# A change to a kernel

A Trainium2 kernel in raw Bass. Each change is traced through the code before it is run; then its result is given, and at the end why.

## The inputs

From the reference program:

~~~python
D_MODEL = 1024
BATCH = 1
SEQ = 1024
DEPTH = 1
CHUNK = 64
N_META = 16
Q_BLOCK = 128
NEG_INF = -1e30
RMS_EPS = 1e-6
ROPE_BASE = 10000.0
MLA_HEADS = 8
MLA_Q_LORA = 256
MLA_KV_LORA = 128
MLA_NOPE = 64
MLA_ROPE = 32
MLA_V = 64
DSA_HEADS = 8
DSA_HEAD_DIM = 64
IDX_HEADS = 8
IDX_DIM = 64
K_SEL_MAX = 256
REL_BUCKETS = 32
REL_MAX_DIST = 128
N_GROUPS = 4
EXPERTS_PER_GROUP = 8
N_EXPERTS = N_GROUPS * EXPERTS_PER_GROUP
TOP_K_EXPERTS = 2
D_EXPERT = 256
MOE_BLOCK = 128
IN_SPLITS = (
    MLA_Q_LORA,
    MLA_KV_LORA,
    MLA_ROPE,
    DSA_HEADS * DSA_HEAD_DIM,
    DSA_HEADS * DSA_HEAD_DIM,
    DSA_HEADS * DSA_HEAD_DIM,
    IDX_HEADS * IDX_DIM,
    IDX_DIM,
    IDX_HEADS,
    D_MODEL,
    D_MODEL,
)
IN_COLS = (MLA_Q_LORA + MLA_KV_LORA + MLA_ROPE + 3 * DSA_HEADS * DSA_HEAD_DIM
           + IDX_HEADS * IDX_DIM + IDX_DIM + IDX_HEADS + 2 * D_MODEL)
kernel_name = "hybrid_mla_dsa_hmoe_chunk_causal"
_drawn_inputs = setup_inputs
def setup_inputs(seed: int = 0) -> dict:
    key = jax.random.key(seed)
    ks = jax.random.split(key, 24)
    f32 = jnp.float32
    nrm = lambda k, shape, fan: jax.random.normal(k, shape, f32) * (fan ** -0.5)
    gain = lambda k, shape: 1.0 + 0.05 * jax.random.normal(k, shape, f32)
    H_A_OUT = MLA_HEADS * MLA_V
    H_B_OUT = DSA_HEADS * DSA_HEAD_DIM
    return {
        "x": jax.random.normal(ks[0], (BATCH, SEQ, D_MODEL), f32),
        "meta_tokens": jax.random.normal(ks[1], (N_META, D_MODEL), f32),
        "norm_mix_g": gain(ks[2], (DEPTH, D_MODEL)),
        "w_in": nrm(ks[3], (DEPTH, D_MODEL, IN_COLS), D_MODEL),
        "mla_cq_norm_g": gain(ks[4], (DEPTH, MLA_Q_LORA)),
        "mla_ckv_norm_g": gain(ks[5], (DEPTH, MLA_KV_LORA)),
        "w_mla_uq": nrm(ks[6], (DEPTH, MLA_Q_LORA, MLA_HEADS * (MLA_NOPE + MLA_ROPE)), MLA_Q_LORA),
        "w_mla_ukv": nrm(ks[7], (DEPTH, MLA_KV_LORA, MLA_HEADS * (MLA_NOPE + MLA_V)), MLA_KV_LORA),
        "w_branch_a": nrm(ks[8], (DEPTH, H_A_OUT, D_MODEL), H_A_OUT),
        "w_branch_b": nrm(ks[9], (DEPTH, H_B_OUT, D_MODEL), H_B_OUT),
        "w_out": nrm(ks[10], (DEPTH, D_MODEL, D_MODEL), D_MODEL),
        "rel_bias": 0.5 * jax.random.normal(ks[11], (REL_BUCKETS, DSA_HEADS), f32),
        "norm_ffn_g": gain(ks[12], (DEPTH, D_MODEL)),
        "w_router_group": nrm(ks[13], (DEPTH, D_MODEL, N_GROUPS), D_MODEL),
        "b_router_group": 0.01 * jax.random.normal(ks[14], (DEPTH, N_GROUPS), f32),
        "w_router_expert": nrm(ks[15], (DEPTH, D_MODEL, N_EXPERTS), D_MODEL),
        "b_router_expert": 0.01 * jax.random.normal(ks[16], (DEPTH, N_EXPERTS), f32),
        "w_exp_gate": nrm(ks[17], (DEPTH, N_EXPERTS, D_MODEL, D_EXPERT), D_MODEL),
        "w_exp_up": nrm(ks[18], (DEPTH, N_EXPERTS, D_MODEL, D_EXPERT), D_MODEL),
        "w_exp_down": nrm(ks[19], (DEPTH, N_EXPERTS, D_EXPERT, D_MODEL), D_EXPERT),
        "norm_final_g": gain(ks[20], (D_MODEL,)),
    }
def setup_inputs(seed=0):
    import zlib
    import numpy as np
    out = dict(_drawn_inputs(seed))
    spreads = {}
    factors = {'mla_cq_norm_g': 3.721,
     'mla_ckv_norm_g': 3.914,
     'b_router_group': 13.826,
     'b_router_expert': 13.754,
     'rel_bias': 3.605}
    for name, (base, spread) in spreads.items():
        noise = np.random.default_rng([zlib.crc32(name.encode()), seed]).standard_normal(out[name].shape)
        drawn = base * np.exp(spread * noise) if base else spread * noise
        out[name] = __import__('jax').numpy.asarray(drawn.astype(out[name].dtype))
    for name, factor in factors.items():
        out[name] = (out[name] * factor).astype(out[name].dtype)
    return out
~~~

## The kernel

This version passes the check below. Parts that the changes do not touch are left out, as marked.

~~~python
from contextlib import ExitStack
import numpy as np
import concourse.bass as bass
from concourse import mybir
ALU = mybir.AluOpType
ACT = mybir.ActivationFunctionType
AX = mybir.AxisListType
F32 = mybir.dt.float32
F32R = mybir.dt.float32r
BF16 = mybir.dt.bfloat16
I32 = mybir.dt.int32
P = 128
D = 1024
T = 1024
META = 16
L = META + T
KT = D // P
NB = T // P
EPS = 1e-6
NEG = -1e30
QL, KVL, ROPE, NOPE, VD = 256, 128, 32, 64, 64
H = 8
HD = 64
QKD = NOPE + ROPE
KSEL = 256
NG, EPG, NE, FE = 4, 8, 32, 256
BUCKETS, MAXD = 32, 128
C_LR, C_QB, C_KB, C_VB, C_QI, C_KI, C_WI, C_GA, C_GB = 0, 416, 928, 1440, 1952, 2464, 2528, 2536, 3560
LR = QL + KVL + ROPE
WID = [META + P * (i + 1) for i in range(NB)]
OFF = [sum(WID[:i]) for i in range(NB + 1)]
THIRD = [(0, 347), (347, 694), (694, L)]
# ... lines 33 to 50 left out
    for at, table in ((K_COS, np.cos(ang)), (K_SIN, np.sin(ang))):
# ... lines 52 to 64 left out
def hybrid_layer(nc, a, out):
    ctx = ExitStack()
    with ctx:
        base = (nc.sbuf_base if isinstance(nc.sbuf_base, int) else nc.sbuf_base()) + 31 & ~31
        def at(name, shape, dt, off):
            return nc.alloc_sbuf_tensor_at(name, shape, dt, offset=base + off)
        in_use = []
        def sem(name):
            in_use.append(nc.alloc_semaphore(name=name))
            return in_use[-1]
# ... lines 75 to 90 left out
        ps = ctx.enter_context(nc.psum_tensor("ps", [P, 8, 512], F32))
        flat = ps[:, :, :].rearrange("p b n -> p (b n)")
        gates_d = dram("gates_d", (2 * KT, P, T), F32)
        rel_d = dram("rel_d", (H, P, REL), F32)
        qb_d = dram("qb_d", (4, P, T), F32)
        kb_d = dram("kb_d", (4, P, L), F32)
        vb_d = dram("vb_d", (L, H * HD), F32)
# ... lines 98 to 100 left out
        def keep(name, cols, dt=F32):
            size = (cols * (2 if dt == BF16 else 4) + 31) & ~31
            t = at(name, [P, cols], dt, small[0])
            small[0] += size
            assert small[0] <= R_H
            return t
        R_H, R_Q, R_K, R_V = 12288, 12288 + 33280, 12288 + 33280 + 32768, 12288 + 2 * 33280 + 32768
        R_M = R_V + 18432
        R_S = R_M + 9472
        R_W = R_S + 18944
        R_X = R_W + 33280
# ... lines 112 to 116 left out
        onesb = keep("onesb", P, BF16)
        gmix = keep("gmix", KT)
        gcq = keep("gcq", 2)
        gckv = keep("gckv", 1)
        nhalf = keep("nhalf", 18)
        ss = keep("ss", 18)
        var = keep("var", 18)
        rstd = keep("rstd", 18)
        wi = keep("wi", H * NB)
        cnt = keep("cnt", NB)
        cand = keep("cand", NB, I32)
        rej = keep("rej", NB, I32)
        bitf = keep("bitf", 1)
# ... lines 130 to 137 stand in the diff
        ident = con[:, K_ID:K_ID + P]
        hT = at("hT", [P, KT, L], F32, R_H)
        QTa = at("QTa", [P, H, T], F32, R_Q)
        KTa = at("KTa", [P, H, L], F32, R_K)
        Va = at("Va", [P, 9, H * VD], F32, R_V)
        mask = at("mask", [P, OFF[NB]], BF16, R_M)
        score = at("score", [P, OFF[NB]], F32, R_S)
        wslot = [at(f"wslot{k}", [P, KT, 512], F32, R_W + 16384 * k) for k in range(2)]
        block = nc.Block
        xb = [at(f"xb{k}", [P, D], F32, R_K + 4096 * k) for k in range(4)]
        xn = [at(f"xn{k}", [P, D], F32, R_Q + 8192 + 4096 * k) for k in range(2)]
        sqj = at("sqj", [P, D], F32, R_Q + 16384)
# ... lines 150 to 152 left out
        s_con, s_gain, s_x, s_sq, s_nh, s_var, s_rstd, s_xn, s_tr, s_hT, s_cb = map(
            sem, ["s_con", "s_gain", "s_x", "s_sq", "s_nh", "s_var", "s_rstd", "s_xn", "s_tr", "s_hT", "s_cb"])
        s_wqi, s_wki, s_rel, s_relp, s_relc, s_reld = map(
            sem, ["s_wqi", "s_wki", "s_rel", "s_relp", "s_relc", "s_reld"])
        s_xs = [s_x] + [sem(f"s_x{k}") for k in range(1, 4)]
# ... lines 158 to 160 left out
        with block() as blk:
            @blk.sync
            def _(sp):
                for b in range(9):
                    if b >= 4:
                        sp.wait_ge(s_xn, b - 3)
                    src = a["x"][0, P * b:P * (b + 1), :] if b < NB else a["meta_tokens"]
                    sp.dma_start(xb[b % 4][0:rows[b], :], src).then_inc(s_xs[b % 4], 16)
# ... lines 169 to 182 left out
                sp.dma_start(rel_d, relf[:, :].unsqueeze(1).to_broadcast([H, P, REL])).then_inc(s_reld, 16)
            @blk.scalar
            def _(act):
                for b in range(9):
# ... lines 187 to 189 left out
                    act.activation(sqj[0:rows[b], :], xb[b % 4][0:rows[b], :], ACT.Square,
                                   accum_out=ss[0:rows[b], b:b + 1]).then_inc(s_sq, 1)
                act.wait_ge(s_relp, 3)
                act.copy(relf[:, :], flat[0:H, 4 * 512:4 * 512 + REL]).then_inc(s_relc, 1)
# ... lines 194 to 206 left out
            def _(dve):
                def evac(b):
                    r = rows[b]
                    for half in range(2):
                        dve.wait_ge(s_tr, 2 * b + half + 1)
                        src = ps[:, (2 * b + half) % 4, :].rearrange("p (k n) -> p k n", k=4)[:, :, 0:r]
# ... lines 213 to 217 left out
                dve.tensor_copy(identb[:, :], ident).then_inc(s_cb, 1)
# ... lines 219 to 271 left out
            def _(sp):
                sp.wait_ge(s_ij, 8)
                sp.dma_start(g_raw[0][:, :, :], w_in[:, :, piece_col[0]:piece_col[0] + 256]).then_inc(s_gws[0], 16)
                sp.wait_ge(s_ij, 11)
                sp.dma_start(g_raw[1][:, :, :], w_in[:, :, piece_col[1]:piece_col[1] + 256]).then_inc(s_gws[1], 16)
                sp.wait_ge(s_reld, 16)
# ... lines 278 to 371 left out
        one = at("one", [P, L], F32, R_X + 8320)
# ... lines 373 to 379 left out
        first = 1
# ... lines 381 to 496 left out
            def _(pool):
                for k in range(4, KT):
                    rest_rows(pool, k, s_hp)
                pool.wait_ge(s_wl, 1)
                for p in range(1, NP):
                    rest(pool, p)
# ... lines 503 to 564 left out
        with block() as blk:
# ... lines 566 to 655 left out
            def _(act):
                for b in range(9):
                    r = rows[b]
                    act.wait_ge(s_lr, b + 1)
                    bank = ps[0:r, b % 2, :]
                    if b:
                        act.wait_ge(s_lsq, 2 * b)
                    if b < NB:
                        act.activation(lrj[0:r, 0:QL], bank[:, 0:QL], ACT.Square,
                                       accum_out=ss[0:r, 2 * b:2 * b + 1]).then_inc(s_lsq, 1)
                    else:
                        act.copy(ss[0:r, 2 * b:2 * b + 1], con[0:r, 0:1]).then_inc(s_lsq, 1)
                    act.activation(lrj[0:r, QL:QL + KVL], bank[:, QL:QL + KVL], ACT.Square,
                                   accum_out=ss[0:r, 2 * b + 1:2 * b + 2]).then_inc(s_lsq, 1)
# ... lines 670 to 672 left out
                for b in range(NB):
                    act.wait_ge(s_qt, b + 1)
                    src = ps[0:QKD, 2 * (b % 2), :].rearrange("p (h n) -> p h n", h=4)
                    act.mul(QTa[0:QKD, 0:4, P * b:P * (b + 1)], src, scale_a).then_inc(s_qea, 1)
# ... lines 677 to 690 left out
            def _(dve):
                chain = [0]
                def link(ins):
                    chain[0] += 1
                    ins.then_inc(s_lc, 1)
# ... lines 696 to 700 left out
                def latents_out(b):
                    r = rows[b]
                    dve.wait_ge(s_lt, b + 1)
                    bank = ps[:, 2 + b % 2, :]
# ... lines 705 to 718 left out
                for b in range(9):
# ... lines 720 to 723 left out
                    bank = ps[0:r, b % 2, :]
# ... lines 725 to 730 left out
                    kr = bank[:, QL + KVL:LR]
# ... lines 732 to 739 left out
                for b in range(NB):
# ... lines 741 to 743 left out
                    o = (4 + 2 * (b % 2)) * 512
                    q = flat[:, o:o + H * QKD].rearrange("p (h c) -> p h c", h=H)
                    link(dve.tensor_copy(qtok[b % 2][:, :, 0:NOPE], q[:, :, 0:NOPE]))
                    c = cosv[:, b, :].unsqueeze(1).to_broadcast([P, H, 16])
                    s = sinv[:, b, :].unsqueeze(1).to_broadcast([P, H, 16])
                    t = [rtmp[:, k, :, :] for k in range(4)]
                    rotate(q[:, :, 64:80], q[:, :, 80:96], qtok[b % 2][:, :, 64:80],
                           qtok[b % 2][:, :, 80:96], c, s, t)
                    linked()
                    dve.sem_inc(s_qn, 1)
                    if b >= 1:
                        q_out(dve, b - 1)
# ... lines 756 to 971 stand in the diff
                pool.wait_ge(s_wb, 32)
        recycle()
        wo = [at(f"wo{k}", [P, KT, 512], F32, (R_V, R_W + 16384)[k]) for k in range(2)]
        wo_rest = [at(f"wo_rest{k}", [P, KT, 512], F32R, (R_V, R_W + 16384)[k]) for k in range(2)]
        wo_lead = [at(f"wo_lead{k}", [P, KT, (512, 256, 256)[k]], F32R, (R_K, R_M, R_S)[k]) for k in range(3)]
        wo_part = [(0, 0, 512), (1, 0, 256), (1, 256, 512)]
        s_ow, s_ol = sem("s_ow"), sem("s_ol")
        def wo_leading(act, n):
            half, lo, hi = wo_part[n]
            act.copy(wo_lead[n][:, :, :], wo[half][:, :, lo:hi]).then_inc(s_ow, 1)
        def wo_remainder(dve, n):
            half, lo, hi = wo_part[n]
            dve.wait_ge(s_ow, n + 1)
            dve.tensor_tensor(wo_rest[half][:, :, lo:hi], wo[half][:, :, lo:hi],
                              wo_lead[n][:, :, :].bitcast(F32), ALU.subtract).then_inc(s_ol, 1)
# ... lines 987 to 989 left out
        s_wo, s_gt, s_bp, s_y1, s_y2, s_y3 = map(
            sem, ["s_wo", "s_gt", "s_bp", "s_y1", "s_y2", "s_y3"])
        s_gts = [s_gt, sem("s_gt1")]
# ... lines 993 to 1019 left out
            def _(act):
                act.wait_ge(s_wo, 32)
                for n in range(2):
                    wo_leading(act, n)
# ... lines 1024 to 1039 left out
            def _(pool):
                for n in range(16):
                    m, part = n // 2, n % 2
                    pool.wait_ge(s_y1, n + 1)
                    pool.wait_ge(s_y2, n + 1)
                    pool.tensor_tensor(yT[:, m, 512 * part:512 * (part + 1)], ytmp[n % 2][:, 0, :],
                                       ytmp[n % 2][:, 1, :], ALU.add).then_inc(s_y3, 1)
# ... lines 1047 to 1053 left out
        s_yh, s_yl = sem("s_yh"), sem("s_yl")
        x2 = [at(f"x2{k}", [P, D], F32, R_W + 4096 * k) for k in range(2)]
        x2T = [at(f"x2T{k}", [P, KT, P], F32, R_W + 8192 + 4096 * k) for k in range(2)]
        s_gf, s_wr, s_xr, s_op, s_h1, s_s2, s_v2, s_r2, s_x2, s_xo, s_t2, s_t2a, s_t2d, s_rp, s_rl, s_rb = map(
            sem, ["s_gf", "s_wr", "s_xr", "s_op", "s_h1", "s_s2", "s_v2", "s_r2", "s_x2", "s_xo", "s_t2",
                  "s_t2a", "s_t2d", "s_rp", "s_rl", "s_rb"])
        s_xrs, s_xos = [s_xr, sem("s_xr1")], [s_xo, sem("s_xo1")]
        with block() as blk:
            @blk.sync
            def _(sp):
                sp.dma_start(gffn[:, :], a["norm_ffn_g"].to_broadcast([P, D])).then_inc(s_gf, 16)
# ... lines 1065 to 1069 left out
                sp.dma_start(rbias[:, 0:4], a["b_router_group"].to_broadcast([P, 4])).then_inc(s_rb, 16)
# ... lines 1071 to 1126 left out
                def turn(b):
                    act.wait_ge(s_t2, 2 * b + 1)
                    if b >= 2:
                        act.wait_ge(s_rp, b - 1)
                    act.copy(x2T[b % 2][:, 0:4, :], ps[:, 4, :].rearrange("p (k n) -> p k n", k=4)).then_inc(s_t2a, 1)
# ... lines 1132 to 1150 left out
            def _(pool):
                for b in range(NB):
                    pool.wait_ge(s_s2, b + 1)
                    pool.tensor_scalar(var[:, b:b + 1], ss[:, b:b + 1], 1.0 / D, EPS, ALU.mult,
                                       ALU.add).then_inc(s_v2, 1)
                    pool.wait_ge(s_v2, b + 1)
                    pool.tensor_tensor(rstd[:, b:b + 1], var[:, b:b + 1], nhalf[:, b:b + 1],
                                       ALU.pow).then_inc(s_r2, 1)
            @blk.vector
            def _(dve):
                def turn(b):
                    dve.wait_ge(s_t2, 2 * b + 2)
                    if b >= 2:
                        dve.wait_ge(s_rp, b - 1)
                    dve.tensor_copy(x2T[b % 2][:, 4:8, :],
                                    ps[:, 5, :].rearrange("p (k n) -> p k n", k=4)).then_inc(s_t2d, 1)
# ... lines 1167 to 1248 left out
    top = t("r_top", 2, NB)
    wgt = t("r_wgt", 2, NB)
    OH = t("r_OH", 2, NB, NE)
    both = t("r_both", NB, NE, dt=BF16)
# ... lines 1253 to 1261 left out
    e_of, p_of, b_of, q_of, s_of, blk_of = (t(f"r_{n}_of", N2) for n in "epbqsk")
# ... lines 1263 to 1271 left out
    keep = R_H
# ... lines 1273 to 1281 left out
        def _(sp):
            for u in range(U):
                load_expert(sp, wts, u, u)
        @blk.scalar
        def _(act):
            act.wait_ge(s_rx, 1)
            act.activation(e4[:, :, :], e4[:, :, :], ACT.Exp).then_inc(s_rx, 1)
            act.wait_ge(s_rx, 3)
            act.activation(ev[:, :, :], ev[:, :, :], ACT.Exp).then_inc(s_rx, 1)
# ... lines 1291 to 1462 left out
    ident = con[:, K_ID:K_ID + P]
    names = ["m_tk", "m_tx", "m_xa", "m_xd", "m_gu", "m_sg", "m_h1", "m_h2", "m_th", "m_ht",
             "m_y", "m_ya", "m_yd", "m_st", "m_dk", "m_xz", "m_wk", "m_ask"]
    S = {n: sem(n) for n in names}
# ... lines 1467 to 1470 left out
        def _(sp):
            with sp.Fori(1, NE // U) as r:
                for u in range(U):
                    sp.wait_ge(S["m_y"], r * U + (u + 1 - U))
                    load_expert(sp, wts, r * U + u, u)
# ... lines 1476 to 1553 left out
            def turn(n, r, u, first, up=True, ahead=True):
                if up:
                    gate_up(pe, n + 1, r + (u + 1) // U, (u + 1) % U, first)
                hidden_T(pe, n, u, first)
                if ahead:
                    xpose(pe, n + 2, r + (u + 2) // U, (u + 2) % U, False)
                down(pe, n, u, first)
# ... lines 1561 to 1665 left out
    S = {n: sem(n) for n in names}
# ... lines 1667 to 1672 left out
        def _(sp):
            with any_used(sp), sp.Fori(0, OVF) as b:
                with used(sp, b):
                    e = sp.value_load(ov_e[0:1, bass.ds(b, 1)], min_val=0, max_val=NE - 1)
                    sp.wait_ge(S["o_done"], b + 1)
                    load_expert(sp, wts, e, 0)
# ... lines 1679 to 1726 left out
        def _(act):
            with any_used(act), act.Fori(0, OVF) as b:
                with used(act, b):
                    act.wait_ge(S["o_gu"], b + 1)
                    act.activation(sg[:, :], ps[:, 2, 0:FE], ACT.Sigmoid).then_inc(S["o_sg"], 1)
# ... lines 1732 to 1782 left out
        def _(pool):
            for b in range(NB):
                pool.wait_ge(s_sq, b + 1)
                pool.tensor_scalar(var[:, b:b + 1], ss[:, b:b + 1], 1.0 / D, EPS, ALU.mult, ALU.add).then_inc(s_v, 1)
                pool.wait_ge(s_v, b + 1)
                pool.tensor_tensor(rstd[:, b:b + 1], var[:, b:b + 1], nhalf[:, b:b + 1], ALU.pow).then_inc(s_r, 1)
# ... lines 1789 to 1821 left out
~~~

## The check

Each version is built for the chip and then run in the instruction-level simulator with its race detector on. The run must end, and the outputs must be finite and agree with the reference within bounds. A version can fail by a data race, a semaphore race, a deadlock, NaN or inf, wrong values, a read of memory that it has not written, or a refusal by the build. The simulator fills memory that was never written with NaN and refuses most reads of bytes that still belong to an earlier tile.

## Change 1, to the kernel above

~~~diff
--- before.py
+++ after.py
@@ -130,8 +130,10 @@
         biti = keep("biti", 1, I32)
         need = keep("need", NB)
         negm = keep("negm", 4)
-        den = keep("den", 4)
-        rec = keep("rec", 4)
+        den = keep("den", 16)
+        rec = keep("rec", 16)
+        top = keep("top", 2)
+        otok = [keep(f"otok{k}", 4 * P) for k in range(2)]
         rbias = keep("rbias", 36)
         rl = keep("rl", NB * 36)
         iota = con[:, K_IOTA:K_IOTA + P]
@@ -756,216 +758,363 @@
                 q_out(dve, NB - 1)
                 for n in range(1, len(kv_jobs), 2):
                     kv_copy(dve, n, s_kvd)
-        pexp = [at(f"pexp{k}", [P, 1152], F32, R_X + 4608 * k) for k in range(2)]
-        pT = [at(f"pT{k}", [P, 9, P], F32, R_X + 9216 + 4608 * k) for k in range(2)]
-        otok = [at(f"otok{k}", [P, P], F32, R_X + 18432 + 512 * k) for k in range(4)]
-        sbias = [at(f"sbias{k}", [P, L], F32, R_W + 16384 + 4160 * k) for k in range(2)]
-        NST = 2 * NB * (H // 2)
-        st = [(j, i, u) for j in range(H // 2) for q in range(NB // 2) for u in range(2) for i in (q, NB - 1 - q)]
-        sbank = [0, 2]
-        def finished(n):
-            return n // 4 * 2 + n % 4 - 2 if 0 <= n < NST and n % 4 >= 2 else None
-        turns, of_step = [], []
-        for n in range(NST + 2):
-            of_step.append(len(turns))
-            if finished(n - 2) is not None:
-                turns.append(("o", n - 2, 0))
-            if n < NST:
-                turns += [("p", n, g) for g in range((st[n][1] + 5) // 4)]
-        of_step.append(len(turns))
-        last_p = {n: k for k, (kind, n, _) in enumerate(turns) if kind == "p"}
-        def attention(tag, q_of, k_of, v, o_out, sparse, tbias, loads):
-            (s_qk, s_mx, s_ml, s_ex, s_t, s_ea, s_ed, s_pv, s_rc, s_on, s_z) = map(
-                sem, [tag + x for x in ("qk", "mx", "ml", "ex", "t", "ea", "ed", "pv", "rc", "on", "z")])
-            def copied(eng, k):
-                eng.wait_ge(s_ea, k // 2 + 1)
-                if k:
-                    eng.wait_ge(s_ed, (k + 1) // 2)
+        KH = [at(f"KH{k}", [P, L], F32R, R_H + 16640 + 4160 * k) for k in range(2)]
+        KL = [at(f"KL{k}", [P, L], F32R, R_H + 16640 + 8320 + 4160 * k) for k in range(2)]
+        VS = [at(f"VS{k}", [P, 9, 2 * VD], F32R, R_W + 16384 + 7168 + 4608 * k) for k in range(2)]
+        px_lo = [at(f"px{i}", [P, P * (i + 2)], F32, R_W + 16384 + 512 * ((0, 2, 5, 9)[i])) for i in range(4)]
+        RING = 4
+        pH = [at(f"pH{k}", [P, 512], F32R, R_X + 4096 * k) for k in range(RING)]
+        pL = [at(f"pL{k}", [P, 512], F32R, R_X + 4096 * k + 2048) for k in range(RING)]
+        oT = [at(f"oT{k}", [P, 512], F32, R_X + 4096 * RING + 2048 * k) for k in range(2)]
+        otmp = [at(f"otmp{k}", [P, 4, VD], F32, R_S + 16384 + 1024 * k) for k in range(2)]
+        OaT = at("OaT", [P, 4, T], F32, R_W)
+        ObT = at("ObT", [P, 4, T], F32, R_S)
+        NSS = 2 * H
+        ORDER = ((0, 1, 2, 3), (5, 4, 7, 6))
+        NTILE = (5, 9)
+        SB = (0, 3 * 512)
+        def block_of(g):
+            return ORDER[g // 4 % 2][g % 4]
+        def low(s, t):
+            return P * max(0, t - 1 - 4 * (s % 2))
+        turns, qk_after = [], {}
+        for s in range(NSS + 2):
+            mine = [("p", s, t) for t in range(NTILE[s % 2])] if s < NSS else []
+            if s >= 2 and (s - 2) // 2 % 2 == 1:
+                mine.insert(2, ("o", s - 2, 0))
+            if 1 <= s <= NSS:
+                mine.insert(4, ("q", s - 1, 0))
+            if s + 1 < NSS:
+                for b in range(4):
+                    qk_after[len(turns) + (b if s % 2 == 0 else 2 * b)] = 4 * (s + 1) + b
+            turns += mine
+        turn_of = {turn: k for k, turn in enumerate(turns)}
+        p_no = {turn: k for k, turn in enumerate(t for t in turns if t[0] == "p")}
+        final_p = max(k for k, turn in enumerate(turns) if turn[0] == "p")
+        pv_after = {k: [n for n in range(k + 1) if turns[n][0] == "p" and min(n + 2, final_p) == k]
+                    for k in range(len(turns))}
+        o_no = {turn: k for k, turn in enumerate(t for t in turns if t[0] == "o")}
+        def last_tile(s):
+            return ("p", s, NTILE[s % 2] - 1)
+        def attention(tag, sparse, px, split, o_out, load):
+            (s_qk, s_mx, s_ml, s_ex, s_t, s_ld, s_rs, s_pv, s_ot, s_qa, s_rc, s_om, s_oe, s_z, s_vz) = map(
+                sem, [tag + x for x in ("qk", "mx", "ml", "ex", "t", "ld", "rs", "pv", "ot", "qa", "rc", "om", "oe",
+                                        "z", "vz")])
+            s_h0, s_hl, s_hr, s_vl, s_vr = map(sem, [tag + x for x in ("h0", "hl", "hr", "vl", "vr")])
+            def bank_of(k):
+                return ps[:, 5 + k % 2, :]
             with block() as blk:
                 @blk.sync
                 def _(sp):
-                    for dst, src, done, pairs in loads:
-                        if pairs:
-                            sp.wait_ge(s_qk, 2 * NB * pairs)
-                        sp.dma_start(dst, src).then_inc(done, 16)
+                    load(sp, s_hr, s_h0, s_vr, s_mx)
                 @blk.tensor
                 def _(pe):
-                    def qk(n):
-                        j, i, u = st[n]
-                        if n >= 2:
-                            pe.wait_ge(s_mx if sparse else s_ex, n - 1)
-                        o, w = sbank[n % 2] * 512, WID[i]
+                    def qk(g):
+                        s, i = g // 4, block_of(g)
+                        h = s // 2
+                        if g % 8 == 0:
+                            if h == 0:
+                                pe.wait_ge(s_h0, 4)
+                            else:
+                                pe.wait_ge(s_hr, 2 * h)
+                        if g >= 2:
+                            pe.wait_ge(s_mx if sparse else s_ex, g - 1)
+                        o, w = SB[g % 2], WID[i]
                         for c in range(0, w, 512):
                             m = min(512, w - c)
                             dst = flat[:, o + c:o + c + m]
                             if sparse:
                                 pe.matmul(dst, identb[:, :], mask[:, OFF[i] + c:OFF[i] + c + m],
                                           start=True, stop=False)
-                                mm = pe.matmul(dst, q_of(j, i, u), k_of(j, u, c, m), start=False, stop=True)
+                                q = split["Q"][h % 2][:, P * i:P * (i + 1)]
+                                pe.matmul(dst, q, KH[h % 2][:, c:c + m], start=False, stop=False)
+                                mm = pe.matmul(dst, q, KL[h % 2][:, c:c + m], start=False, stop=True)
                             else:
                                 lo = max(c, w - 64)
                                 tail = lo < c + m
-                                mm = pe.matmul(dst, q_of(j, i, u), k_of(j, u, c, m), start=True,
-                                               stop=not tail)
+                                qh = split["q_lead"][h % 2][0:QKD, P * i:P * (i + 1)]
+                                ql = split["q_rest"][h % 2][0:QKD, P * i:P * (i + 1)]
+                                pe.matmul(dst, qh, KH[h % 2][0:QKD, c:c + m], start=True, stop=False)
+                                pe.matmul(dst, qh, KL[h % 2][0:QKD, c:c + m], start=False, stop=False)
+                                mm = pe.matmul(dst, ql, KH[h % 2][0:QKD, c:c + m], start=False, stop=not tail)
                                 if tail:
                                     mm = pe.matmul(flat[:, o + lo:o + c + m], identb[:, :],
                                                    dmaskb[:, lo - (w - 64):c + m - (w - 64)],
                                                    start=False, stop=True)
                         mm.then_inc(s_qk, 1)
                     def turn(k):
-                        kind, n, g = turns[k]
-                        if kind == "p":
-                            pe.wait_ge(s_ex, n + 1)
-                        else:
-                            pe.wait_ge(s_on, n + 1)
+                        kind, s, t = turns[k]
+                        if kind == "p" and t == 0:
+                            pe.wait_ge(s_ex, 4 * s + 4)
+                        if kind == "q":
+                            pe.wait_ge(s_ot, s + 1)
+                        if kind == "o":
+                            pe.wait_ge(s_om, s + 1)
                         if k >= 2:
-                            pe.wait_ge(s_ea if k % 2 == 0 else s_ed, k // 2)
-                        bank = ps[:, 5 + k % 2, :]
-                        if kind == "p":
-                            for t in range(4 * g, min(4 * g + 4, st[n][1] + 2)):
-                                mm = pe.transpose(bank[:, P * (t % 4):P * (t % 4 + 1)],
-                                                  pexp[n % 2][:, P * t:P * (t + 1)], ident)
-                        else:
-                            mm = pe.transpose(bank[:, 0:P], otok[finished(n) % 4][:, :], ident)
+                            before = turns[k - 2]
+                            if before[0] == "p":
+                                pe.wait_ge(s_rs, p_no[before] + 1)
+                            elif before[0] == "q":
+                                pe.wait_ge(s_qa, before[1] + 1)
+                            else:
+                                pe.wait_ge(s_oe, o_no[before] + 1)
+                        bank = bank_of(k)
+                        for b in range(low(s, t) // P if kind == "p" else 0, 4):
+                            dst = bank[:, P * b:P * (b + 1)]
+                            if kind == "p":
+                                mm = pe.transpose(dst, px[4 * (s % 2) + b][:, P * t:P * (t + 1)], ident)
+                            elif kind == "q":
+                                mm = pe.transpose(dst, oT[s % 2][:, P * b:P * (b + 1)], ident)
+                            else:
+                                mm = pe.transpose(dst, otok[s % 2][:, P * b:P * (b + 1)], ident)
                         mm.then_inc(s_t, 1)
-                    def pv(n):
-                        j, i, u = st[n]
-                        if sparse and n == 0:
-                            pe.wait_ge(s_vb, 32)
-                        copied(pe, last_p[n])
-                        if n >= 1:
-                            pe.wait_ge(s_on, n)
-                        h = 2 * j + u
-                        for t in range(i + 2):
-                            r = P if t <= i else META
-                            mm = pe.matmul(ps[:, 7, 0:VD], pT[n % 2][0:r, t, :],
-                                           v[0:r, t, VD * h:VD * (h + 1)], start=(t == 0), stop=(t == i + 1))
-                        mm.then_inc(s_pv, 1)
-                    pe.wait_ge(s_z, 2)
-                    if sparse:
-                        pe.wait_ge(s_qb, 16)
-                        pe.wait_ge(s_kb, 16)
-                    qk(0)
-                    for n in range(NST + 2):
-                        if n + 1 < NST:
-                            qk(n + 1)
-                        mine = range(of_step[n], of_step[n + 1])
-                        for k in mine[:2]:
-                            turn(k)
-                        if 1 <= n <= NST:
-                            pv(n - 1)
-                        for k in mine[2:]:
-                            turn(k)
-                def copies(eng, n, parity, late=False):
-                    mine = range(of_step[n], of_step[n + 1])
-                    for k in mine[2:] if late else mine[:2]:
-                        if k % 2 != parity:
-                            continue
-                        kind, m, g = turns[k]
-                        eng.wait_ge(s_t, k + 1)
-                        copy = eng.copy if parity == 0 else eng.tensor_copy
-                        bank = ps[:, 5 + k % 2, :]
-                        if kind == "p":
-                            if m >= 2:
-                                eng.wait_ge(s_pv, m - 1)
-                            c = min(4, st[m][1] + 2 - 4 * g)
-                            ins = copy(pT[m % 2][:, 4 * g:4 * g + c, :],
-                                       bank[:, 0:P * c].rearrange("p (t q) -> p t q", t=c))
-                        else:
-                            j, i, _u = st[m]
-                            ins = copy(o_out[:, j, P * i:P * (i + 1)], bank[:, 0:P])
-                        ins.then_inc(s_ea if parity == 0 else s_ed, 1)
+                    def pv(k):
+                        kind, s, t = turns[k]
+                        h, n, lo = s // 2, p_no[turns[k]], low(s, t)
+                        if t == 0:
+                            pe.wait_ge(s_vr, 2 * (h + 1))
+                            if s >= 1:
+                                pe.wait_ge(s_ot, s)
+                        pe.wait_ge(s_rs, n + 1)
+                        v, dst = VS[h % 2][:, t, :], ps[:, 7, lo:512]
+                        pe.matmul(dst, v, pH[n % RING][:, lo:512], start=(t == 0), stop=False)
+                        pe.matmul(dst, v, pL[n % RING][:, lo:512], start=False,
+                                  stop=(t == NTILE[s % 2] - 1)).then_inc(s_pv, 1)
+                    pe.wait_ge(s_z, len(px))
+                    for g in range(4):
+                        qk(g)
+                    for k in range(len(turns)):
+                        turn(k)
+                        for n in pv_after[k]:
+                            pv(n)
+                        if k in qk_after:
+                            qk(qk_after[k])
                 @blk.scalar
                 def _(act):
-                    def exp(n):
-                        i = st[n][1]
-                        act.wait_ge(s_ml, n + 1)
-                        if n >= 2:
-                            act.wait_ge(s_t, last_p[n - 2] + 1)
-                        if n >= 4:
-                            act.wait_ge(s_rc, n - 3)
-                        o, w = sbank[n % 2] * 512, WID[i]
-                        src = sbias[n % 2][:, 0:w] if sparse else flat[:, o:o + w]
-                        act.activation(pexp[n % 2][:, 0:w], src, ACT.Exp, bias=negm[:, n % 4:n % 4 + 1],
-                                       scale=1.0, accum_out=den[:, n % 4:n % 4 + 1]).then_inc(s_ex, 1)
-                    act.wait_ge(s_z, 2)
-                    exp(0)
-                    for n in range(NST + 2):
-                        copies(act, n, 0)
-                        if n + 1 < NST:
-                            exp(n + 1)
-                        copies(act, n, 0, late=True)
+                    def exp(g):
+                        s, i = g // 4, block_of(g)
+                        act.wait_ge(s_ml, g + 1)
+                        if s >= 2:
+                            act.wait_ge(s_t, turn_of[last_tile(s - 2)] + 1)
+                        if s >= 4:
+                            act.wait_ge(s_rc, s - 3)
+                        o, w, c = SB[g % 2], WID[i], 4 * (s % 4) + i % 4
+                        src = sbias[g % 2][:, 0:w] if sparse else flat[:, o:o + w]
+                        act.activation(px[i][:, 0:w], src, ACT.Exp, bias=negm[:, g % 4:g % 4 + 1], scale=1.0,
+                                       accum_out=den[:, c:c + 1]).then_inc(s_ex, 1)
+                    split["first lead"](act, s_h0)
+                    act.wait_ge(s_z, len(px))
+                    for g in range(4):
+                        exp(g)
+                    for k in range(len(turns)):
+                        kind, s, t = turns[k]
+                        if kind == "p":
+                            n, lo = p_no[turns[k]], low(s, t)
+                            act.wait_ge(s_t, k + 1)
+                            if n >= RING:
+                                act.wait_ge(s_pv, n - RING + 1)
+                            act.copy(pH[n % RING][:, lo:512], bank_of(k)[:, lo:512]).then_inc(s_ld, 1)
+                        elif kind == "o":
+                            act.wait_ge(s_t, k + 1)
+                            act.copy(o_out[:, s // 4, 512 * (s % 2):512 * (s % 2 + 1)], bank_of(k)).then_inc(s_oe, 1)
+                        for before in pv_after[k]:
+                            done = turns[before][1]
+                            if turns[before] != last_tile(done):
+                                continue
+                            act.wait_ge(s_pv, p_no[turns[before]] + 1)
+                            if done >= 2:
+                                act.wait_ge(s_t, turn_of[("q", done - 2, 0)] + 1)
+                            act.copy(oT[done % 2][:, :], ps[:, 7, :]).then_inc(s_ot, 1)
+                        if k - 1 in qk_after:
+                            exp(qk_after[k - 1])
                 @blk.vector
                 def _(dve):
-                    def row_max(n):
-                        j, i, u = st[n]
-                        dve.wait_ge(s_qk, n + 1)
-                        o, w = sbank[n % 2] * 512, WID[i]
-                        if n >= 4:
-                            dve.wait_ge(s_ex, n - 3)
+                    def row_max(g):
+                        s, i = g // 4, block_of(g)
+                        dve.wait_ge(s_qk, g + 1)
+                        o, w = SB[g % 2], WID[i]
+                        if g >= 4:
+                            dve.wait_ge(s_ex, g - 3)
                         if sparse:
-                            h = 2 * j + u
-                            if n >= 2:
-                                dve.wait_ge(s_ex, n - 1)
-                                dve.wait_ge(s_ml, n - 1)
-                            dve.wait_ge(s_tb[h], 16)
+                            h = s // 2
+                            if g >= 2:
+                                dve.wait_ge(s_ex, g - 1)
+                                dve.wait_ge(s_ml, g - 1)
+                            dve.wait_ge(s_tb[h % 2], 16 * (h // 2 + 1))
                             c = P * (NB - 1 - i)
-                            dve.tensor_tensor_reduce(sbias[n % 2][:, 0:w], flat[:, o:o + w],
-                                                     tbias[:, h, c:c + w], 1.0, -3.0e38, ALU.add,
-                                                     ALU.max, rec[:, n % 2:n % 2 + 1]).then_inc(s_mx, 1)
-                            dve.wait_ge(s_mx, n + 1)
-                            dve.tensor_scalar(negm[:, n % 4:n % 4 + 1], rec[:, n % 2:n % 2 + 1], -1.0, None,
+                            dve.tensor_tensor_reduce(sbias[g % 2][:, 0:w], flat[:, o:o + w], tb[h % 2][:, c:c + w],
+                                                     1.0, -3.0e38, ALU.add, ALU.max,
+                                                     top[:, g % 2:g % 2 + 1]).then_inc(s_mx, 1)
+                            dve.wait_ge(s_mx, g + 1)
+                            dve.tensor_scalar(negm[:, g % 4:g % 4 + 1], top[:, g % 2:g % 2 + 1], -1.0, None,
                                               ALU.mult).then_inc(s_ml, 1)
                         else:
-                            dve.tensor_reduce(negm[:, n % 4:n % 4 + 1], flat[:, o:o + w], AX.X, ALU.max,
+                            dve.tensor_reduce(negm[:, g % 4:g % 4 + 1], flat[:, o:o + w], AX.X, ALU.max,
                                               negate=True).then_inc(s_ml, 1)
-                    def norm(n):
-                        dve.wait_ge(s_ex, n + 1)
-                        if n >= 2:
-                            dve.wait_ge(s_on, n - 1)
-                        dve.reciprocal(rec[:, 2 + n % 2:3 + n % 2], den[:, n % 4:n % 4 + 1]).then_inc(s_rc, 1)
-                        dve.wait_ge(s_rc, n + 1)
-                        dve.wait_ge(s_pv, n + 1)
-                        slot = n // 4 * 2 % 4 + n % 2
-                        before = n - n % 4 - 8 + n % 2 + 2
-                        if before >= 0:
-                            dve.wait_ge(s_t, turns.index(("o", before, 0)) + 1)
-                        u = st[n][2]
-                        dve.tensor_scalar(otok[slot][:, VD * u:VD * (u + 1)], ps[:, 7, 0:VD],
-                                          rec[:, 2 + n % 2:3 + n % 2], None, ALU.mult).then_inc(s_on, 1)
+                    for i in range(NB):
+                        dve.memset(px[i][:, WID[i]:P * (i + 2)], 0.0).then_inc(s_z, 1)
+                    split["first rest"](dve, s_h0)
+                    for g in range(4):
+                        row_max(g)
+                    for k in range(len(turns)):
+                        kind, s, t = turns[k]
+                        if kind == "p":
+                            if t == 0:
+                                dve.wait_ge(s_ex, 4 * s + 4)
+                                c = 4 * (s % 4)
+                                if s >= 4:
+                                    dve.wait_ge(s_om, s - 3)
+                                dve.reciprocal(rec[:, c:c + 4], den[:, c:c + 4]).then_inc(s_rc, 1)
+                            n, lo = p_no[turns[k]], low(s, t)
+                            dve.wait_ge(s_ld, n + 1)
+                            dve.tensor_tensor(pL[n % RING][:, lo:512], bank_of(k)[:, lo:512],
+                                              pH[n % RING][:, lo:512].bitcast(F32), ALU.subtract).then_inc(s_rs, 1)
+                        elif kind == "q":
+                            dve.wait_ge(s_t, k + 1)
+                            if s >= 2:
+                                dve.wait_ge(s_om, s - 1)
+                            both = bank_of(k).rearrange("p (b l c) -> p b c l", b=4, l=2)
+                            dve.tensor_reduce(otmp[s % 2][:, :, :], both, AX.X, ALU.add).then_inc(s_qa, 1)
+                        if k in qk_after:
+                            row_max(qk_after[k])
+                @blk.gpsimd
+                def _(pool):
+                    def scaled(s):
+                        u, c = s // 2 % 2, 4 * (s % 4)
+                        pool.wait_ge(s_qa, s + 1)
+                        pool.wait_ge(s_rc, s + 1)
+                        if s >= 4:
+                            before = ("o", 4 * (s // 4) - 4 + 2 + s % 2, 0)
+                            pool.wait_ge(s_t, turn_of[before] + 1)
+                        pool.tensor_tensor(otok[s % 2][:, :].rearrange("p (b c) -> p b c", b=4)[:, :, VD * u:VD * (u + 1)],
+                                           otmp[s % 2][:, :, :],
+                                           rec[:, c:c + 4].unsqueeze(2).to_broadcast([P, 4, VD]),
+                                           ALU.mult).then_inc(s_om, 1)
+                    def values(h):
+                        if h >= 2:
+                            pool.wait_ge(s_pv, p_no[last_tile(2 * (h - 2) + 1)] + 1)
+                        split["values"](pool, h, s_vl, s_vr)
                     for k in range(2):
-                        dve.memset(pexp[k][:, :], 0.0).then_inc(s_z, 1)
-                    row_max(0)
-                    for n in range(NST + 2):
-                        if n + 1 < NST:
-                            row_max(n + 1)
-                        copies(dve, n, 1)
-                        copies(dve, n, 1, late=True)
-                        if 1 <= n <= NST:
-                            norm(n - 1)
-        OaT = at("OaT", [P, 4, T], F32, R_W)
-        ObT = at("ObT", [P, 4, T], F32, R_S)
-        QbT = at("QbT", [P, 4, T], F32, R_Q)
-        KbT = at("KbT", [P, 4, L], F32, R_K)
-        Vb = at("Vb", [P, 9, H * HD], F32, R_V)
-        tbias = at("tbias", [P, H, L], F32, R_H)
-        s_qb, s_kb, s_vb = sem("s_qb"), sem("s_kb"), sem("s_vb")
-        s_tb = [sem(f"s_tb{h}") for h in range(H)]
+                        pool.memset(VS[k][:, 8, :].bitcast(F32), 0.0).then_inc(s_vz, 1)
+                    pool.wait_ge(s_vz, 2)
+                    values(0)
+                    split["queries"](pool, 1, s_hl, s_hr)
+                    for s in range(NSS):
+                        h = (s + 1) // 2
+                        if s % 2 == 1:
+                            if h < H:
+                                values(h)
+                            if h + 1 < H:
+                                pool.wait_ge(s_qk, 8 * h)
+                                split["queries"](pool, h + 1, s_hl, s_hr)
+                        elif h + 1 < H:
+                            split["keys"](pool, h + 1, s_hl, s_hr)
+                        if s >= 1:
+                            scaled(s - 1)
+                    scaled(NSS - 1)
+        px_hi = [at(f"px{i}", [P, P * (i + 2)], F32, R_S + 512 * (0, 6, 13, 21)[i - 4]) for i in range(4, NB)]
+        q_lead = [at(f"q_lead{k}", [P, T], F32R, R_H + 4096 * k) for k in range(2)]
+        q_rest = [at(f"q_rest{k}", [P, T], F32R, R_H + 8192 + 4096 * k) for k in range(2)]
+        def a_first_lead(act, s_h0):
+            act.copy(q_lead[0][0:QKD, :], QTa[0:QKD, 0, :]).then_inc(s_h0, 1)
+            act.copy(KH[0][0:QKD, :], KTa[0:QKD, 0, :]).then_inc(s_h0, 1)
+        def a_first_rest(dve, s_h0):
+            dve.wait_ge(s_h0, 2)
+            dve.tensor_tensor(q_rest[0][0:QKD, :], QTa[0:QKD, 0, :], q_lead[0][0:QKD, :].bitcast(F32),
+                              ALU.subtract).then_inc(s_h0, 1)
+            dve.tensor_tensor(KL[0][0:QKD, :], KTa[0:QKD, 0, :], KH[0][0:QKD, :].bitcast(F32),
+                              ALU.subtract).then_inc(s_h0, 1)
+        def a_queries(pool, h, s_hl, s_hr):
+            pool.tensor_copy(q_lead[h % 2][0:QKD, :], QTa[0:QKD, h, :]).then_inc(s_hl, 1)
+            pool.wait_ge(s_hl, 2 * h - 1)
+            pool.tensor_tensor(q_rest[h % 2][0:QKD, :], QTa[0:QKD, h, :], q_lead[h % 2][0:QKD, :].bitcast(F32),
+                               ALU.subtract).then_inc(s_hr, 1)
+        def a_keys(pool, h, s_hl, s_hr):
+            pool.tensor_copy(KH[h % 2][0:QKD, :], KTa[0:QKD, h, :]).then_inc(s_hl, 1)
+            pool.wait_ge(s_hl, 2 * h)
+            pool.tensor_tensor(KL[h % 2][0:QKD, :], KTa[0:QKD, h, :], KH[h % 2][0:QKD, :].bitcast(F32),
+                               ALU.subtract).then_inc(s_hr, 1)
+        def split_values(pool, h, raw, s_vl, s_vr):
+            to = VS[h % 2]
+            pool.tensor_copy(to[:, 0:8, 0:VD], raw[:, 0:8, :]).then_inc(s_vl, 1)
+            pool.tensor_copy(to[0:META, 8, 0:VD], raw[0:META, 8, :]).then_inc(s_vl, 1)
+            pool.wait_ge(s_vl, 2 * (h + 1))
+            pool.tensor_tensor(to[:, 0:8, VD:2 * VD], raw[:, 0:8, :], to[:, 0:8, 0:VD].bitcast(F32),
+                               ALU.subtract).then_inc(s_vr, 1)
+            pool.tensor_tensor(to[0:META, 8, VD:2 * VD], raw[0:META, 8, :], to[0:META, 8, 0:VD].bitcast(F32),
+                               ALU.subtract).then_inc(s_vr, 1)
+        def a_values(pool, h, s_vl, s_vr):
+            split_values(pool, h, Va[:, :, VD * h:VD * (h + 1)], s_vl, s_vr)
+        attention("a_", False, px_lo + px_hi,
+                  {"q_lead": q_lead, "q_rest": q_rest, "first lead": a_first_lead, "first rest": a_first_rest,
+                   "queries": a_queries, "keys": a_keys, "values": a_values}, OaT, lambda *done: None)
+        px_hi = [at(f"pxb{i}", [P, P * (i + 2)], F32, R_H + 512 * (0, 6, 13, 21)[i - 4]) for i in range(4, NB)]
+        KR = [at(f"KR{k}", [P, L], F32, R_K + 4160 * k) for k in range(2)]
+        QR = [at(f"QR{k}", [P, T], F32, R_K + 8320 + 4096 * k) for k in range(2)]
+        QS = [at(f"QS{k}", [P, T], F32R, R_Q + 4096 * k) for k in range(2)]
+        sbias = [at(f"sbias{k}", [P, L], F32, R_V + 4160 * k) for k in range(2)]
+        tb = [at(f"tb{k}", [P, L], F32, (R_Q + 8192, R_V + 8320)[k]) for k in range(2)]
+        VR = [at(f"VR{k}", [P, 9, HD], F32, (R_Q + 12352, R_V + 12480)[k]) for k in range(2)]
+        s_qr, s_kr, s_vd, s_tb = ([sem(f"s_{nm}{k}") for k in range(2)] for nm in ("qr", "kr", "vd", "tb"))
         skewed = [bass.AP(tensor=rel_d.tensor, offset=h * P * REL + P - 1, ap=[[REL - 1, P], [1, L]])
                   for h in range(H)]
-        attention("a_", lambda j, i, u: QTa[0:QKD, 2 * j + u, P * i:P * (i + 1)],
-                  lambda j, u, c, m: KTa[0:QKD, 2 * j + u, c:c + m], Va, OaT, False, None,
-                  [(tbias[:, h, :], skewed[h], s_tb[h], 0) for h in range(H)]
-                  + [(QbT[:, :, :], qb_d.rearrange("j p t -> p j t"), s_qb, 2),
-                     (KbT[:, :, :], kb_d.rearrange("j p t -> p j t"), s_kb, 2)])
         wbr = [at(f"wbr{k}", [P, 4, D], F32, (R_Q + 16384, R_K + 16640)[k]) for k in range(2)]
         s_wb = sem("s_wb")
-        attention("b_", lambda j, i, u: QbT[64 * u:64 * u + 64, j, P * i:P * (i + 1)],
-                  lambda j, u, c, m: KbT[64 * u:64 * u + 64, j, c:c + m], Vb, ObT, True, tbias,
-                  [(Vb[:, 0:8, :], vb_d[0:T, :].rearrange("(t p) c -> p t c", p=P), s_vb, 0),
-                   (Vb[0:META, 8, :], vb_d[T:L, :], s_vb, 0)]
-                  + [(wbr[k][:, :, :], a[name][0].rearrange("(k p) c -> p k c", p=P), s_wb, 0)
-                   for k, name in enumerate(("w_branch_a", "w_branch_b"))])
+        def b_load(sp, s_hr, s_h0, s_vr, s_mx):
+            for h in range(H):
+                j, u, k = h // 2, h % 2, h % 2
+                if h == 2:
+                    sp.wait_ge(s_h0, 4)
+                if h >= 3:
+                    sp.wait_ge(s_hr, 2 * (h - 2) - 1)
+                for dup in range(2):
+                    sp.dma_start(QR[k][64 * dup:64 * (dup + 1), :], qb_d[j, 64 * u:64 * (u + 1), :]).then_inc(s_qr[k], 16)
+                if h >= 3:
+                    sp.wait_ge(s_hr, 2 * (h - 2))
+                for dup in range(2):
+                    sp.dma_start(KR[k][64 * dup:64 * (dup + 1), :], kb_d[j, 64 * u:64 * (u + 1), :]).then_inc(s_kr[k], 16)
+                if h >= 2:
+                    sp.wait_ge(s_mx, 8 * (h - 1))
+                sp.dma_start(tb[k][:, :], skewed[h]).then_inc(s_tb[k], 16)
+                if h >= 2:
+                    sp.wait_ge(s_vr, 2 * (h - 1))
+                c = slice(HD * h, HD * (h + 1))
+                sp.dma_start(VR[k][:, 0:8, :], vb_d[0:T, c].rearrange("(t p) c -> p t c", p=P)).then_inc(s_vd[k], 16)
+                sp.dma_start(VR[k][0:META, 8, :], vb_d[T:L, c]).then_inc(s_vd[k], 16)
+                if h == 1:
+                    for k, name in enumerate(("w_branch_a", "w_branch_b")):
+                        sp.dma_start(wbr[k][:, :, :], a[name][0].rearrange("(k p) c -> p k c", p=P)
+                                     ).then_inc(s_wb, 16)
+        def b_first_lead(act, s_h0):
+            act.wait_ge(s_qr[0], 32)
+            act.copy(QS[0][:, :], QR[0][:, :]).then_inc(s_h0, 1)
+            act.wait_ge(s_kr[0], 32)
+            act.copy(KH[0][:, :], KR[0][:, :]).then_inc(s_h0, 1)
+        def b_first_rest(dve, s_h0):
+            dve.wait_ge(s_h0, 2)
+            dve.tensor_tensor(QS[0][64:128, :], QR[0][64:128, :], QS[0][64:128, :].bitcast(F32),
+                              ALU.subtract).then_inc(s_h0, 1)
+            dve.tensor_tensor(KL[0][:, :], KR[0][:, :], KH[0][:, :].bitcast(F32), ALU.subtract).then_inc(s_h0, 1)
+        def b_queries(pool, h, s_hl, s_hr):
+            k = h % 2
+            pool.wait_ge(s_qr[k], 32 * (h // 2 + 1))
+            pool.tensor_copy(QS[k][:, :], QR[k][:, :]).then_inc(s_hl, 1)
+            pool.wait_ge(s_hl, 2 * h - 1)
+            pool.tensor_tensor(QS[k][64:128, :], QR[k][64:128, :], QS[k][64:128, :].bitcast(F32),
+                               ALU.subtract).then_inc(s_hr, 1)
+            pool.wait_ge(s_hr, 2 * h - 1)
+        def b_keys(pool, h, s_hl, s_hr):
+            k = h % 2
+            pool.wait_ge(s_kr[k], 32 * (h // 2 + 1))
+            pool.tensor_copy(KH[k][:, :], KR[k][:, :]).then_inc(s_hl, 1)
+            pool.wait_ge(s_hl, 2 * h)
+            pool.tensor_tensor(KL[k][:, :], KR[k][:, :], KH[k][:, :].bitcast(F32), ALU.subtract).then_inc(s_hr, 1)
+        def b_values(pool, h, s_vl, s_vr):
+            pool.wait_ge(s_vd[h % 2], 32 * (h // 2 + 1))
+            split_values(pool, h, VR[h % 2][:, :, :], s_vl, s_vr)
+        attention("b_", True, px_lo + px_hi,
+                  {"Q": QS, "first lead": b_first_lead, "first rest": b_first_rest,
+                   "queries": b_queries, "keys": b_keys, "values": b_values}, ObT, b_load)
         with block() as blk:
             @blk.gpsimd
             def _(pool):
~~~

### Trace

1. Hunks in order.
 - Small tiles: `den`, `rec` grow to 16 columns; `top` and two `otok` of 512 columns are new.
 - The large hunk replaces the step machinery with 16 supersteps (head `s // 2`, half `s % 2`). New tiles are `KH`, `KL`, `VS`, `px`, `pH`, `pL`, `oT` and `otmp`. Score banks start at 0 and 3, turns use banks 5 and 6, PV uses 7. About 20 semaphores serve each call, and gpsimd gains a stream.
 - The `a_` call splits from `QTa`, `KTa`, `Va`. The `b_` call streams heads through `QR`, `KR`, `VR`, `tb`.

2. Do the regions overlap?
 - R_H: `q_lead`/`q_rest` fill 0..16384, and `KH`/`KL` fill 16640..33280, exactly up to R_Q. In b, `px_hi` is 30*512 = 15360, below 16640.
 - R_W: `OaT` 16384, `px_lo` 14*512 = 7168, `VS` from 23552 to 32768, under 33280.
 - R_S: `px_hi` 15360 or `ObT` 16384, then `otmp` to 18432, under 18944.
 - R_X: 16384 + 4096 = 20480, the same end as the old `otok`.
 - R_K in b: `KR` 8320, `QR` to 16512, `wbr[1]` from 16640 to 33024.
 - R_Q in b: `QS` 8192, `tb[0]` to 12352, `VR[0]` to 14656, `wbr[0]` from 16384.
 - R_V in b: 8320, 12480, 14784 under 18432.
 The layout is disjoint. The small area grows by 4192 bytes under `assert small[0] <= R_H`; its total rests partly on omitted lines.

3. Does the odd score slot reach bank 5? It starts at float 1536 and bank 5 at 2560. Width 1040 would reach 2576, but `ORDER` is (5,4,7,6), so block 7 has even g. Odd g sees at most block 6: 1536 + 912 = 2448. The even slot ends at 1040, inside bank 2. Clear.

4. Tile arithmetic. For s=0, t=0,1 give low 0, t=2 gives 128 and t=4 gives 384. Block b has tiles 0..b+1, so the included blocks are b >= t-1. For odd s, t=8 gives 384, block 7 only. Every transpose stays inside `P * (i + 2)` columns. The columns past `WID[i]` come from the eight `memset`s counted by `s_z`, for which both PE and ACT wait. `VS` tile 8 rows 16..127 are zeroed and `s_vz` 2 awaited before `values(0)`. No unwritten byte enters PV there.

5. PSUM bits in bank 7. Tile 0 has `start=(t == 0)` over all 512 columns; later tiles add to a suffix. The Trainium skill (PSUM page) says a start clears the whole bank's bits and later matmuls add where set, which fits. Tile 0 first waits `s_ot >= s`, the previous evacuation. The score groups also open with a full-chunk start, then add two or three products.

6. Turn banks. PE turn k waits for the consumer of k-2: `s_rs` for p, `s_qa` for q, `s_oe` for o. On a p turn ACT reads first and increments `s_ld`, then DVE reads after it and increments `s_rs`. The two engines never touch the bank together. Ring: ACT copy n waits `s_pv >= n-3`, the PV of n-4; DVE's `pL` write follows through `s_ld`.

7. Can PE, ACT and DVE lock? The prologue does g=0..3. `qk(2)` waits `s_ex` or `s_mx` at 1, supplied by step 0. In s=0, qk 4..7 follow turns 0..3; ACT does `exp(4)` at turn 1. `qk(6)` after turn 2 needs `exp(4)`, reached once turn 1 is transposed. In s=1, qk 8..11 follow offsets 0,2,4,6, and exps come one later, before s=2's first turn wants `s_ex` 12. PV for turn n comes at n+2. ACT's `oT` copy for s sits at last tile + 2, while q(s) is at offset 4 of s+1. At the end `final_p` issues all remaining PVs; then come o14, q15, o15. `o14` needs `s_om` 15, from pool at s=15. No cycle.

8. Pool order. Values(0), queries(1), then s=0 keys(1); s=1 values(1), queries(2) waiting `s_qk` 8, scaled(0); s=2 keys(2), scaled(1); s=3 values(2), queries(3) waiting `s_qk` 16, scaled(2). Does the wait of 16 block on scaled(2)? g 12..15 issue in s=2's first four turns, with no o turn there. For s=4, o(2) needs scaled(2), issued at pool s=3. Queries(4) waits 24; g 20..23 follow s=4's first turns, whose o(2) is already supplied. Last: values(7) at s=13, keys(7) at s=12. Query and key rests alternate, so `s_hr` is 2h-1 then 2h, and PE waits 2h. Slots are rewritten only after the head two back has all 8 scores.

9. Small buffers. `den` column 4*(s%4)+b is rewritten after `s_rc >= s-3`; `rec` after `s_om >= s-3`. `px` reuse waits for the last transpose of s-2. `otmp` waits scaled(s-2). `otok` for s=4 waits turn o2, for s=5 o3. `oT` waits q(s-2). `negm` waits `s_ex` g-3; `sbias` and `top` wait `s_ex`, `s_ml` g-1. Each closes on its printed wait.

10. Loads in b. h=2 reuses `QR[0]`, `KR[0]` after `s_h0` 4, which includes ACT's copies and DVE's subtractions. h=3 waits `s_hr` 1 and 2, pool's reads of head 1. `tb` waits `s_mx` 8(h-1), `VR` waits `s_vr` 2(h-1). The Trainium skill (DMA page) warns that DMAs sharing a semaphore can fill a count early. Here both DMAs of a slot are awaited at the full 32, and the next pair starts only after a reader that waited. SP order: h=2's stall for `s_mx` 8 needs head 0 only, already loaded; h=3 stalls at 16, needing head 1. The rebinding of `k` in the `wbr` loop is last in its iteration.

11. Values. Dense: lead*KH + lead*KL + rest*KH. Sparse: rows 0..63 lead and 64..127 rest against duplicated KH and KL, the full product. The in-place subtraction on rows 64..127 has equal start partitions. PV gives value lead in rows 0..63 and rest in 64..127; after the q transpose, `"p (b l c) -> p b c l"` sums both. The result uses `s // 4` and natural block order, matching `px[4 * (s % 2) + b]`.

12. Legality. Pool touches only SBUF. The DVE subtraction has one PSUM input. Matmul widths stay within one bank. F32R operands are written through F32R tiles, except the zero memset through `bitcast(F32)`. Whether the builder objects to that memset cannot be read here, and the Trainium skill does not say. The semaphore count rests on omitted allocations too.

13. Weighing: no race, cycle or missing write appears. The riskiest new access is rewriting `QS`/`q_lead` slots from gpsimd while PE scores, closed by `pool.wait_ge(s_qk, 8 * h)`. The remaining doubt is a build refusal over small space, semaphores or the F32 zero fill. The forecast is a pass.

Verdict before the run: it passes the check (chance of passing: 77 in 100).

### Result

The version passed the check. It also gave the right result on a Trainium2 chip.

## Why change 1 passed

A near version failed with a data race:

~~~text
RaceCondition: Serialization hazard (Pool instruction with Q7 core 0 reading SBUF partitions 64-79 then Pool instruction with Q7 core 4 reading SBUF partitions 64-79): the earlier instruction is Pool instruction #154 and engine Pool is only synchronized with Pool instructions through #153 when the current instruction issues; two Q7 cores both reading, or both writing, the same 16 SBUF partitions at the same time can corrupt data and hang the Pool engine (seen on trn2 hardware). Make the Pool engine wait for the earlier instruction's completion before it issues the current one.
Earlier instruction:
[cut]
~~~

From that version to this one:

~~~diff
--- before.py
+++ after.py
@@ -1103,4 +1103,5 @@
             pool.tensor_tensor(QS[k][64:128, :], QR[k][64:128, :], QS[k][64:128, :].bitcast(F32),
                                ALU.subtract).then_inc(s_hr, 1)
+            pool.wait_ge(s_hr, 2 * h - 1)
         def b_keys(pool, h, s_hl, s_hr):
             k = h % 2
~~~

The easiest place to break is the Pool stream in the sparse call. `b_queries` subtracts in place on `QS[k][64:128, :]`. By the settled core map, counted from the start partition, Q7 core 0 serves partitions 64-79 there. The next Pool compute instruction after `b_queries(1)` is the copy `KH[k][:, :]` from `KR[k][:, :]` in `b_keys(1)`. It starts at partition 0, so core 4 serves 64-79. For later heads the next one is `scaled(s - 1)`, also from partition 0.

`b_keys` first waits on `s_kr`, a load, and that says nothing of the subtraction. The line that orders the pair is `pool.wait_ge(s_hr, 2 * h - 1)`. The subtraction raises `s_hr` to 1 for head 1, 3 for head 2 and 13 for head 7, exactly the awaited values.

The near version lacks only this line. Its message names core 0 and then core 4 on "SBUF partitions 64-79", with Pool synchronized only through #153 while the earlier instruction is #154. The detail of that earlier instruction is cut, but the one added line awaits the subtraction of `b_queries`, and with it the version passes, so that subtraction is the earlier instruction. The rule comes from the message: two cores must not both read, or both write, the same 16 partitions at once. The GPSIMD engine page of the Trainium skill adds that consecutive Pool instructions are no barrier between cores.

Before the subtraction, `pool.wait_ge(s_hl, 2 * h - 1)` orders the full-width copy in the same way.

The trace in hindsight. The forecast rested on steps 6 to 10, whose waits and counts recount correctly. The decisive line was missed: step 8 traces Pool order only for cycles and slot reuse, and step 11 sees "The in-place subtraction on rows 64..127" without asking which Q7 core serves those rows. Step 13 therefore names the `s_qk` wait as the riskiest point. The small-space total and semaphore count rested on left-out lines, and the zero fill through `bitcast(F32)` was left open; the result settles all three, as the build accepted them.

To carry over. When a change adds a gpsimd compute instruction whose operands start at a nonzero partition, check that Pool waits for completion between it and each other Pool instruction in which another core reads the same 16 partitions that it reads, or writes the same 16 that it writes.
